# A change to a kernel

A Trainium2 kernel in raw Bass. Each change is traced through the code before it is run; then its result is given, and at the end why.

## The inputs

From the reference program:

~~~python
D_MODEL = 1024
BATCH = 1
SEQ = 512
DEPTH = 2
GRID_W = 64
CTX_LEN = 256
EPS = 1e-6
F_MIN = 1e-6
A_HEAD_DIM = 128
A_HEADS = D_MODEL // (2 * A_HEAD_DIM)
A_WIDTH = A_HEADS * A_HEAD_DIM
HGRN_CHUNK = 64
B_GROUPS = 4
B_WIDTH = D_MODEL - A_WIDTH
B_GROUP_DIM = B_WIDTH // B_GROUPS
B_CHUNK = 128
EV_IN = 5 * A_WIDTH + 2 * B_WIDTH
C_WIDTH = D_MODEL // 4
C_GROUPS = 4
C_GROUP_DIM = C_WIDTH // C_GROUPS
MLA_V_DIM = 128
MLA_HEADS = (D_MODEL - C_WIDTH) // MLA_V_DIM
MLA_NOPE = 128
MLA_ROPE = 64
MLA_QK = MLA_NOPE + MLA_ROPE
Q_LORA = 384
KV_LORA = 256
OD_IN = C_WIDTH + Q_LORA + KV_LORA + MLA_ROPE
ROPE_THETA = 10000.0
ATTN_BLOCK = 128
D_FF = 2816
CONV_W = 3
HEAD_DIM = 64
MIX_WIDTH = D_MODEL
A_HEADS_2 = MIX_WIDTH // 2 // HEAD_DIM
A_PATTERNS = ((128, 1), (512, 4), (2048, 16))
B_HEADS = MIX_WIDTH // 2 // (2 * HEAD_DIM)
C_HEADS = MIX_WIDTH // HEAD_DIM
C_KV_HEADS = C_HEADS // 4
C_HALF_WINDOW = 128
Q_BLOCK = 128
A_WIDTH_2 = A_HEADS_2 * HEAD_DIM
def setup_inputs(seed=0):
    out = dict(first_inputs(seed))
    for name, value in second_inputs(seed + 1).items():
        if name != "x":
            out[name + "_2"] = value
    return out
def setup_inputs(seed=0):
    import zlib
    import numpy as np
    out = dict(_drawn_inputs(seed))
    spreads = {}
    factors = {'ctx': 6.542,
     'norm_mix_w': 7.765,
     'norm_ffn_w': 6.514,
     'ev_onorm_w': 8.0,
     'ev_vnorm_w': 8.0,
     'ev_bs': 3.59,
     'od_qa_norm_w': 8.0,
     'od_w_qb': 2.852,
     'od_kva_norm_w': 8.0,
     'od_q_norm_w': 8.0,
     'od_k_norm_w': 8.0,
     'ffn_conv_b': 8.0,
     'ada_b_2': 4.487,
     'norm_g_2': 5.438,
     'diff_lq1_2': 8.0,
     'diff_lk1_2': 8.0,
     'diff_lq2_2': 8.0,
     'diff_lk2_2': 8.0,
     'diff_subln_g_2': 8.0,
     'c_sink_2': 5.434}
    for name, (base, spread) in spreads.items():
        noise = np.random.default_rng([zlib.crc32(name.encode()), seed]).standard_normal(out[name].shape)
        drawn = base * np.exp(spread * noise) if base else spread * noise
        out[name] = jnp.asarray(drawn.astype(out[name].dtype))
    for name, factor in factors.items():
        out[name] = (out[name] * factor).astype(out[name].dtype)
    return out
~~~

## The kernel

This version passes the check below. Parts that the changes do not touch are left out, as marked.

~~~python
from contextlib import ExitStack
import itertools
import numpy as np
import concourse.bass as bass
from concourse import mybir
F32 = mybir.dt.float32
F32R = mybir.dt.float32r
U32 = mybir.dt.uint32
ALU = mybir.AluOpType
ACT = mybir.ActivationFunctionType
AX = mybir.AxisListType
P = 128
D = 1024
KT = D // P
S = 512
CTX = 256
T = S + CTX
SEGS = [(0, S), (S, CTX)]
FF = 2816
FT = FF // P
# ... lines 21 to 39 left out
    at, out = 0, {}
# ... lines 41 to 54 left out
    up1=(2 * FT, D), down1=(FT, D), winE=(32, D), woutE=(8, D), winC=(20, D), woutC=(8, D),
)
SPLIT_BEFORE, _n = {}, 0
for _name, (_k, _) in SPLIT.items():
    SPLIT_BEFORE[_name] = _n
    _n += _k
B8 = tuple(range(8))
B5 = tuple(range(5))
V_RUNS = dict(
    win0=((6, 2, 4, 256, 12, 6),), win1=((6, 2, 4, 256, 12, 6),), wmlp=((2, 2, 4, 256, 4, 6), (4, 2, 4, 256, 7, 6)),
    winE=((8, 4, 2, 512, 8, 4), (20, 4, 2, 512, 20, 4)), winC=((10, 2, 4, 256, 10, 4),),
# ... lines 66 to 71 left out
SUMS = dict(
    adaT=(FIRST_MODS, (4, 5)), n0=(4, (0, 1, 2, 3)), win0=(19, B5), hgS0=(30, B5), hgK0=(14, (5,)), hgU0=(12, (6,)), ro0=(5, (5, 6)),
# ... lines 74 to 86 stand in the diff
    total, out = [0] * n_rings, {}
    for name, row in table.items():
# ... lines 89 to 94 left out
def bank_use(stage, k, loops=0):
# ... lines 96 to 105 left out
ADDED = ("n0", "n1", "n3", "n5", "n6")
PAIRED = (("n2", 0), ("n4", 0))
# ... lines 108 to 113 stand in the diff
BANDED_ORDER = [8 * a + r + 4 * x for a in range(2) for r in range(4) for x in range(2)]
class Step:
    def __init__(self, eng, sem):
        self.eng, self.sem, self.n = eng, sem, 0
    def mark(self, ins):
        self.n += 1
        ins.then_inc(self.sem, 1)
        return self.n
    def link(self, ins):
        self.eng.wait_ge(self.sem, self.mark(ins))
    def settle(self):
        if self.n:
            self.eng.wait_ge(self.sem, self.n)
# ... lines 127 to 133 left out
def two_blocks(nc, dram, out):
    with ExitStack() as ctx:
        def sb(name, *shape):
            return ctx.enter_context(nc.sbuf_tensor(name, [P, *shape], F32))
        def sem(name):
            return ctx.enter_context(nc.semaphore(name))
        ps = ctx.enter_context(nc.psum_tensor("ps", [P, 8, 512], F32))
        const, vecs = sb("const", CONST_N), sb("vecs", VECS_N)
        with nc.sbuf_tensor("residual_rounded", [P, KT * T], F32R) as place:
            XBR = place[:]
        XB = sb("XB", KT * T)
        mod = sb("mod", 2, 48, 2)
        mod2 = sb("mod2", 2, 24)
# ... lines 147 to 149 left out
        small = sb("small", 96)
        with nc.sbuf_tensor("squares_rounded", [P, NSQ, S], F32R) as place:
# ... lines 152 to 157 left out
        with nc.sbuf_tensor("added_rounded", [P, T], F32R) as place:
            SAR = place[:]
        SA = sb("SA", T)
        ARENA = 27292
        RING, HB = NSLOT * SLOT, KT * T
        def parts(name, at, *shape):
            with nc.sbuf_tensor(f"{name}_before", [P, at], F32), nc.sbuf_tensor(name, [P, *shape], F32R) as place:
                assert at + int(np.prod(shape)) <= RING + HB + ARENA
            return place[:]
# ... lines 167 to 175 stand in the diff
        IN_W0 = parts("in_parts_w0", ARENA_AT + WK_AT, 7, S)
        IN_R = parts("in_parts_r", ARENA_AT + WK_AT + 7 * S, 14, S)
# ... lines 178 to 191 left out
        arena = sb("arena", ARENA)
# ... lines 193 to 203 left out
        def carve(*shapes, at=0):
            views = []
            for shape in shapes:
                n = int(np.prod(shape))
                v = arena[:, at:at + n]
                if len(shape) > 1:
                    names = [f"d{i}" for i in range(len(shape))]
                    v = v.rearrange(f"p ({' '.join(names)}) -> p {' '.join(names)}",
                                    **dict(zip(names[1:], shape[1:])))
                views.append(v)
# ... lines 214 to 219 stand in the diff
        def tiles(flat, at, k, n):
# ... lines 221 to 225 left out
        bank_full = [sem(f"bank_full{b}") for b in B8]
        bank_free = [sem(f"bank_free{b}") for b in B8]
        part_hi, part_lo = sem("part_hi"), sem("part_lo")
        act_step, dve_step, pool_step = sem("act_step"), sem("dve_step"), sem("pool_step")
# ... lines 230 to 236 left out
        y_out = sem("y_out")
# ... lines 238 to 243 stand in the diff
        ada_row = sem("ada_row")
        x_in = sem("x_in")
        raw_full, raw_spent, down_spent = ([sem(f"{x}{p}") for p in range(2)] for x in ("raw_full", "raw_spent", "down_spent"))
# ... lines 247 to 251 left out
        def bank_ap(stage, k):
            return ps[:, bank_use(stage, k)[0], :]
        def open_bank(eng, stage, k, loops=0):
            b, used = bank_use(stage, k, loops)
            if not (isinstance(used, int) and used == 0):
                eng.wait_ge(bank_free[b], used)
            return ps[:, b, :]
        def sums_done(ins, stage, k):
            ins.then_inc(bank_full[bank_use(stage, k)[0]], 1)
        def await_sums(eng, stage, k, loops=0):
            b, used = bank_use(stage, k, loops)
            eng.wait_ge(bank_full[b], used + 1)
            return ps[:, b, :]
        def taken(ins, stage, k):
            ins.then_inc(bank_free[bank_use(stage, k)[0]], 1)
        def await_taken(eng, stage, k, loops=0):
            b, used = bank_use(stage, k, loops)
            eng.wait_ge(bank_free[b], used + 1)
        def await_all_taken(eng, stage, n=None):
            n = SUMS[stage][0] if n is None else n
            for k in range(max(0, n - len(SUMS[stage][1])), n):
                await_taken(eng, stage, k)
        def split_use(stage, k, pairs=0):
            n = SPLIT_BEFORE[stage] + k
            return n % 2, pairs + n // 2
        def load_split(eng, stage, k, row, pairs=0):
            p, used = split_use(stage, k, pairs)
            if not (isinstance(used, int) and used == 0):
                eng.wait_ge(raw_spent[p], used)
            L = SPLIT[stage][1]
            eng.dma_start(RAW[p][:, 0:L], dram[stage][row]).then_inc(raw_full[p], 16)
# ... lines 283 to 288 left out
        def down_sum(stage, m, s):
            x, y = divmod(m, KT // 2)
            return SUMS[stage][0] // 2 * x + (KT // 2 + y // 2 if s else y)
        def down_uses(stage, x, i):
            return DOWN_BEFORE[stage] + RUN // 2 * x + i + 1
        def v_chunk(stage, k):
            unended = 0
            for x, runs in V_RUNS.items():
                for run in runs:
                    first, n = run[0:2]
                    if x == stage and first <= k < first + n:
# ... lines 300 to 309 stand in the diff
                if c == RUN - 1:
# ... lines 311 to 317 stand in the diff
                await_sums(eng, stage, LAST_SUM[stage](k))
        def split_hi(stage, k, pairs=0, spent=None):
            p, used = split_use(stage, k, pairs)
            nc.scalar.wait_ge(raw_full[p], (used + 1) * 16)
            if spent:
                await_spent(nc.scalar, *spent)
            elif before(stage, k):
                await_spent(nc.scalar, *before(stage, k))
            L = SPLIT[stage][1] if k < SPLIT[stage][0] else D
            nc.scalar.activation(WH[p][:, 0:L], RAW[p][:, 0:L], ACT.Copy).then_inc(w_hi, 1)
        def split_lo(stage, k, pairs=0):
            p, _ = split_use(stage, k, pairs)
            L = SPLIT[stage][1]
            nc.gpsimd.wait_ge(w_hi, 2 * pairs + (SPLIT_BEFORE[stage] + k + 1))
            nc.gpsimd.tensor_tensor(WL[p][:, 0:L], RAW[p][:, 0:L], WH[p][:, 0:L].bitcast(F32), ALU.subtract)\
                .then_inc(raw_spent[p], 1)
        def await_parts(eng, stage, k, pairs=0):
            p, used = split_use(stage, k, pairs)
            eng.wait_ge(raw_spent[p], used + 1)
            return WH[p], WL[p]
# ... lines 338 to 364 left out
        def add_pairs(stage, k, tiles_):
            for j in tiles_:
                nc.gpsimd.wait_ge(sq_ready, square_no(stage, k, j) + 1)
                a, b = (square_at(stage, k, x) for x in (j - 1, j))
                nc.gpsimd.tensor_tensor(b, a, b, ALU.add).then_inc(sq_pair, 1)
# ... lines 370 to 377 left out
        def spread_sum(stage, k):
            return (stage, k) if stage == "nqk" else (stage, k + batch_of(stage, k) + 1)
# ... lines 380 to 395 left out
        def square(stage, k, j):
            to = square_place(nc.scalar, stage, k, j)
            nc.scalar.activation(to, ITEMS[stage][k][0][j], ACT.Square).then_inc(sq_ready, 1)
# ... lines 399 to 414 left out
        def mean(pe, stage, k, some=None):
# ... lines 416 to 484 left out
        def scale_tile(stage, k, j, tick=None):
# ... lines 486 to 496 left out
        def scale(stage, k):
            for j in range(len(ITEMS[stage][k][0])):
                scale_tile(stage, k, j)
        def await_scaled(eng, stage, k, j):
            if j == KT - 1:
                await_taken(eng, *spread_sum(stage, k))
            else:
                eng.wait_ge(t_ready, (KT - 1) * (PARTED[stage] + k) + j + 1)
        def shift_even(stage, k):
            _, _, _, dsts, shifts, _, _ = ITEMS[stage][k]
# ... lines 507 to 515 stand in the diff
                    ins = nc.scalar.activation(dsts[j], dsts[j], ACT.Identity, bias=shifts[j])
                ins.then_inc(h_hi, 1)
        def even_low(stage, k, j):
            _, _, _, dsts, shifts, highs, lows = ITEMS[stage][k]
# ... lines 520 to 522 left out
        def odd_low(stage, k, j):
            _, _, _, dsts, _, highs, lows = ITEMS[stage][k]
            nc.gpsimd.wait_ge(h_hi, KT * (PARTED[stage] + k) + j + 1)
            nc.gpsimd.tensor_tensor(lows[j], dsts[j], highs[j].bitcast(F32), ALU.subtract).then_inc(h_odd, 1)
        def scale_parted(stage, k):
# ... lines 528 to 533 stand in the diff
                    even_low(stage, k, j - 2)
# ... lines 535 to 540 stand in the diff
                x = X[s]
# ... lines 542 to 559 left out
        def split_features(pe, stage, c, sums, g, kt, width, src, segs, ready=None, loops=0, pairs=0):
# ... lines 561 to 609 left out
        def h_parts(norm):
            lo = LOW[LOW_AT[norm]]
            return lambda s, k: (HH[s][:, k, :], lo[s][:, k, :])
# ... lines 613 to 615 left out
        def h_there(pe, norm):
            return lambda s, k: pe.wait_ge(h_odd if k % 2 else h_even, (KT // 2) * (PARTED[norm] + s) + k // 2 + 1)
# ... lines 618 to 661 left out
        VSQ, = carve((24, P), at=4 * T)
# ... lines 663 to 668 stand in the diff
        hg_e = sem("hg_e")
# ... lines 670 to 682 left out
        STEPS = hgrn_steps()
# ... lines 684 to 729 left out
        G_BEFORE = (0, FT)
# ... lines 731 to 738 stand in the diff
            (2, S), (3, S), (2, T), (1, T), (6, S), (3, S), (6, T), (6, 6, P), (3, T), (3, 6, P), (S,), (S,))
# ... lines 740 to 763 left out
        (E_QA, E_KA, E_VA, E_QB, E_KB, E_VB, E_G, E_SP, E_T, E_BIAS) = carve(
            (4, S), (4, S), (4, 4, P), (4, S), (4, S), (4, 4, P), (8, S), (6, S), (2, 2, 4, P), (2, 2 * 896))
        (C_Q, C_K, C_V, C_G) = carve((8, S), (2, S), (4, 2, P), (8, S))
# ... lines 767 to 796 left out
        ITEMS = dict(
            n0=modulated(0, 0, (0, 1), "n0"), ro0=readout_items(0), ro1=readout_items(1), n1=modulated(0, 1, (0, 1), "n1"),
            n2=modulated(1, 0, (0, 1), "n2"), nlat=lat_items(), nqk=qk_items(), n3=modulated(1, 1, (0,), "n3"),
            n4=modulated2(0, "n4"), nB=subln_items(), n5=modulated2(1, "n5"), n6=final_items(),
        )
# ... lines 802 to 804 left out
        def means(pe, stage):
            before = ()
            for batch in batches(stage):
                for k in batch:
                    mean(pe, stage, k)
                for k in before:
                    spread(pe, stage, k)
                before = batch
            for k in before:
                spread(pe, stage, k)
# ... lines 815 to 829 left out
        def _(sp):
# ... lines 831 to 870 left out
            def tables(kind, pairs):
                for p in pairs:
                    pp = PAIRS_BEFORE[kind] + p
                    if pp >= 2:
                        k2 = kind if p >= 2 else "a" if kind == "b" else "b"
                        p2 = pp - 2 - PAIRS_BEFORE[k2]
                        await_taken(sp, k2 + "S", 8 * p2 + 7)
                    sp.dma_start(E_BIAS[:, pp % 2, 0:BIAS_PAIR[kind]], dram["bias_" + kind][p])\
                        .then_inc(e_bias[pp % 2], 16)
            for stage, (n, _) in SPLIT.items():
# ... lines 881 to 886 stand in the diff
                if n % 2:
# ... lines 888 to 900 stand in the diff
                    tables("a", range(2, 4))
# ... lines 902 to 912 left out
        def _(pe):
# ... lines 914 to 1045 left out
            def project_out(stage, hi, lo, segs, before):
                g = 0
                for c in range(KT):
                    g = split_features(pe, stage, c, stage, g, KT, P,
                                       lambda s, k: (seg_of(hi, k, s), seg_of(lo, k, s)), segs,
                                       ready=(lambda s, k: pe.wait_ge(y_lo, before + k + 1)) if c == 0 else None)
# ... lines 1052 to 1061 stand in the diff
                        wh, wl = await_parts(pe, down, k, pairs)
                        pe.wait_ge(g_lo, 2 * pairs + (G_BEFORE[l] + k + 1))
# ... lines 1064 to 1082 left out
                        if not stop:
                            ins.then_inc(down_spent[p], 1)
# ... lines 1085 to 1088 left out
                    with pe.Fori(0, RUN // 2 - 1) as i:
# ... lines 1090 to 1106 stand in the diff
                    mean(pe, "nlat", 0)
# ... lines 1108 to 1111 left out
            for c in range(9):
                split_features(pe, "qb", c, "qb", c, 3, P, lambda s, k: (QLH[:, k, :], QLL[:, k, :]), (0,),
                               ready=(lambda s, k: pe.wait_ge(lat_lo, k + 1)) if c == 0 else None)
# ... lines 1115 to 1201 left out
            for u in range(24 + 3):
# ... lines 1203 to 1207 left out
                    m_values(u - 3)
# ... lines 1209 to 1223 stand in the diff
                Q, K, VT = dict(a=(E_QA, E_KA, E_VA), b=(E_QB, E_KB, E_VB), c=(C_Q, C_K, C_V))[kind]
# ... lines 1225 to 1284 left out
            attention("a")
# ... lines 1286 to 1298 stand in the diff
            means(pe, "n6")
        @block.scalar
        def _(act):
            A = nc.scalar.activation
            act.wait_ge(const_in, 32)
            act.wait_ge(cs_ready, 1)
            A(cs[:, :, 0], V("c"), ACT.Silu).then_inc(cs_ready, 1)
# ... lines 1306 to 1454 left out
            def ffn(l, segs, after):
# ... lines 1456 to 1468 stand in the diff
                        p = split_use(down, RUN * x + c)[0]
                        A(GS[:, p, 0, :, 0:width], inner_pair(c, width, i), ACT.Copy).then_inc(g_hi, 1)
# ... lines 1471 to 1474 left out
                    if x:
                        load_table(ROOT)
                        for j in range(KT // 2):
                            await_taken(act, down, down_sum(down, j, 0))
                            square(after, 0, j)
                    with act.Fori(0, RUN // 2 - 1) as i:
                        for c in range(2, 4):
                            split_hi(down, RUN * x + c, i, (down, RUN * x + c - 2, i))
# ... lines 1483 to 1488 stand in the diff
                load_table(ROOT)
                for k in range(KT):
                    split_hi(stage, k + 2) if k + 2 < KT else after and split_hi(after, k + 2 - KT)
# ... lines 1492 to 1510 stand in the diff
            dst = [M_C[:, 0, :], M_C[:, 1, :]] + [M_QL[:, k, :] for k in range(3)]
            dst += [seg_of(M_KV, k, s) for k in range(2) for s in range(2)] + [seg_of(M_PE, 0, s) for s in range(2)]
# ... lines 1513 to 1522 stand in the diff
                if g == 1:
                    for j in range(NSQ, KT):
                        await_taken(act, "down0", down_sum("down0", j, 1))
# ... lines 1526 to 1602 left out
            await_all_taken(act, "mL")
# ... lines 1604 to 1621 stand in the diff
                    taken(A(E_G[:, g - 24, :], bank[:, :], ACT.Silu), "winE", g)
                elif dst[g]:
                    bank = await_sums(act, "winE", g)
# ... lines 1625 to 1654 left out
            await_all_taken(act, "bL")
            load_table(ROOT)
            roots("nB")
# ... lines 1658 to 1665 stand in the diff
                bank = await_sums(act, "winC", g)
                if g < 10:
                    to, scale = (C_Q[:, g, :], 0.125) if g < 8 else (C_K[:, g - 8, :], 1.0)
# ... lines 1669 to 1678 left out
        def _(pool):
# ... lines 1680 to 1737 left out
            parted = dict(up0="n1", winM="n2", up1="n3", winE="n4", winC="n5")
            for stage, (n, _) in SPLIT.items():
                if stage in ("win0", "win1", "wmlp"):
                    continue
                first = 0
                if stage in parted:
# ... lines 1744 to 1755 stand in the diff
                if stage == "kvb":
                    for c in range(2):
                        split_lo(stage, c)
                    await_all_taken(pool, "qb")
# ... lines 1760 to 1790 left out
        def _(dve):
# ... lines 1792 to 1982 left out
            def add_out(stage, segs, scalar, norm):
                for k in range(KT + 1):
# ... lines 1985 to 1990 left out
                                  stage, g)
# ... lines 1992 to 2010 stand in the diff
                            STT(FA[:, c, a + 1:a + n], bank[:, 0:n - 1], cw[:, bass.ds(i * 2 + c, 1)],
                                FA[:, c, a + 1:a + n], ALU.mult, ALU.add).then_inc(ffn_tap[c], 1)
# ... lines 2013 to 2026 stand in the diff
                        dve.wait_ge(g_hi, i * 2 + (G_BEFORE[l] + RUN * x + c + 1))
                        TT(GS[:, p, 1, :, 0:width], inner_pair(c, width, i), GS[:, p, 0, :, 0:width].bitcast(F32),
                           ALU.subtract).then_inc(g_lo, 1)
                    for c in range(2):
                        g_low(c)
                    with dve.Fori(0, RUN // 2 - 1) as i:
# ... lines 2033 to 2038 stand in the diff
                        for y in range(KT // 2):
                            m = KT // 2 * x + y
                            u = down_sum(down, m, s)
                            bank = await_sums(dve, down, u)[:, (y % per) * n:(y % per + 1) * n]
# ... lines 2043 to 2048 stand in the diff
                    TT(lo[:, k, :], y[:, k, 0:n], hi[:, k, :].bitcast(F32), ALU.subtract).then_inc(y_lo, 1)
            y_low(Y, YH0, YL0, T, 0)
            dve.wait_ge(x_in, 64)
# ... lines 2052 to 2060 stand in the diff
            for k in range(3):
# ... lines 2062 to 2122 left out
                    m_inverse((u - 5) // 4)
# ... lines 2124 to 2131 stand in the diff
                    taken(nc.vector.tensor_copy(v[:, j, :, :], bank[:, :].rearrange("p (q n) -> p q n", n=P)),
# ... lines 2133 to 2206 left out
            await_all_taken(dve, "winE")
# ... lines 2208 to 2210 left out
            await_all_taken(dve, "nB")
            TT(HL[:, 4:8, :], HL[:, 4:8, :], E_G[:, 4:8, :], ALU.mult).then_inc(y_ready, 1)
# ... lines 2213 to 2218 stand in the diff
                                            bank[:, :].rearrange("p (t q n) -> p t q n", t=2, q=2)), "winC", 10 + j)
            step.link(TS(SINKS, V("sink"), -1.0, None, ALU.mult))
            await_all_taken(dve, "winC")
# ... lines 2222 to 2275 left out
    pairs = lambda x: x.reshape(-1, 2, P, x.shape[-1]).transpose(0, 2, 1, 3).reshape(-1, P, 2 * x.shape[-1])
# ... lines 2277 to 2294 left out
        down = a["ffn_w_down"][l].reshape(FT, P, D)
# ... lines 2296 to 2314 left out
        for first, n, per, width, _, _ in runs:
# ... lines 2316 to 2356 left out
~~~

## The check

Each version is built for the chip and then run in the instruction-level simulator with its race detector on. The run must end, and the outputs must be finite and agree with the reference within bounds. A version can fail by a data race, a semaphore race, a deadlock, NaN or inf, wrong values, a read of memory that it has not written, or a refusal by the build. The simulator fills memory that was never written with NaN and refuses most reads of bytes that still belong to an earlier tile.

## Change 1, to the kernel above

~~~diff
--- before.py
+++ after.py
@@ -74,13 +74,13 @@
     win1=(19, B5), hgS1=(30, B5), hgK1=(14, (5,)), hgU1=(12, (6,)), ro1=(5, (5, 6)),
     wmlp=(14, B5), sv=(8, B8), wout0=(16, B8),
     n1=(4, B8), up0=(88, B8), down0=(12, B8),
-    n2=(4, (5, 6, 7)), winM=(11, B5), nlat=(6, (5, 6, 7)), qb=(9, B8), ropek=(1, (7,)), kvb=(24, B5), nqkM=(2, (5,)), nqk=(21, (6, 7)),
+    n2=(4, (5, 6)), n2d=(2, (7, 4)), winM=(11, B5), nlat=(6, (5, 6, 7)), qb=(9, B8), ropek=(1, (7,)), kvb=(24, B5), nqkM=(2, (5,)), nqk=(21, (6, 7)),
     fa=(4, (0, 1, 2, 3)), ropeq=(3, (0, 1, 2)), fb=(2, (3, 4)),
     mS=(24, (0, 2)), mT=(24, (4,)), mV=(6, (6,)), mL=(6, (7,)), woutM=(8, B8),
-    n3=(2, B8), up1=(44, (0, 1, 2, 3)), down1=(8, B8),
-    n4=(2, B8), winE=(32, B8), aS=(32, (0, 1, 2, 3)), aT=(32, (4, 5)), aV=(4, (6,)), aL=(4, (7,)),
+    n3=(2, (6, 7)), n3d=(2, (4, 5)), up1=(44, (0, 1, 2, 3)), down1=(8, B8),
+    n4=(2, (2, 3)), n4d=(2, (4, 5)), winE=(32, B8), aS=(32, (0, 1, 2, 3)), aT=(32, (4, 5)), aV=(4, (6,)), aL=(4, (7,)),
     bS=(32, (0, 1, 2, 3)), bT=(16, (4, 5)), bV=(4, (6,)), bL=(4, (7,)), nB=(5, B8), woutE=(8, B8),
-    n5=(2, B8), winC=(20, B8), cS=(64, (0, 1, 2, 3)), cT=(64, (4, 5)), cV=(8, (6,)), cL=(8, (7,)), woutC=(8, B8),
+    n5=(2, (6, 7)), n5d=(2, (4, 5)), winC=(20, B8), cS=(64, (0, 1, 2, 3)), cT=(64, (4, 5)), cV=(8, (6,)), cL=(8, (7,)), woutC=(8, B8),
     n6=(2, B8),
 )
 def uses(table, n_rings, ring):
@@ -108,6 +108,9 @@
 BATCHED = dict(ro0=(range(4),), ro1=(range(4),), nlat=(range(5),), nqk=(range(9), range(9, 21)), nB=(range(4),))
 RS_COLS = 48
 PARTED = dict(n0=0, n1=2, n2=4, n3=6, n4=7, n5=8)
+DEFERRED = dict(n2="winM", n3="up1", n4="winE", n5="winC")
+U_HALF = S // 2 + 2
+U_SIZE = KT * 2 * U_HALF
 PAIRS = dict(a=4, b=4, c=8)
 PAIRS_BEFORE = dict(a=0, b=4, c=8)
 UNITS_BEFORE = dict(a=0, b=16, c=32)
@@ -167,9 +170,12 @@
         H_AT, ARENA_AT = RING, RING + HB
         WHR, WLR = parts("w_high", 2 * D, 2, D), parts("w_low", 4 * D, 2, D)
         HH = (parts("h_high", H_AT, KT, S), parts("h_ctx_high", H_AT + KT * S, KT, CTX))
-        LOW_AT = dict(n1=24 * T, n2=15 * T, n3=24 * T, n4=32 * S, n5=32 * S)
+        LOW_AT = dict(n1=24 * T, n2=15 * T, n3=24 * T, n4=32 * S + 64, n5=32 * S + 64)
         LOW = {at: (parts(f"h_low{at}", ARENA_AT + at, KT, S), parts(f"h_ctx_low{at}", ARENA_AT + at + KT * S, KT, CTX))
                for at in sorted(set(LOW_AT.values()))}
+        U_AT = dict(n2=(24 * T, 24 * T + U_SIZE), n3=(16 * S, 16 * S + U_SIZE), n4=(24 * S, 32 * S + 64 + KT * S),
+                    n5=(16 * S, 16 * S + U_SIZE))
+        UNS = {x: [parts(f"unscaled{x}{j}", ARENA_AT + at, KT, 2, U_HALF) for j, at in enumerate(ats)] for x, ats in U_AT.items()}
         YH0, YL0 = (parts(f"y{x}_both", ARENA_AT + x * KT * T, KT, T) for x in (1, 2))
         YH, YLo = (parts(f"y{x}", ARENA_AT + x * KT * S, KT, S) for x in (0, 1))
         WK_AT = 18 * T
@@ -214,6 +220,7 @@
                 at += n
             assert at <= ARENA, at
             return views
+        ROW = SA[:, 0:S]
         XL = XB[:, 0:KT * S].rearrange("p (k n) -> p k n", k=KT)
         XC = XB[:, KT * S:].rearrange("p (k n) -> p k n", k=KT)
         X, H = (XL, XC), (HL, HC)
@@ -238,6 +245,7 @@
         h_ready = sem("h_ready")
         lb_step = sem("lb_step")
         out_done = sem("out_done")
+        u_hi, u_lo, u_row = sem("u_hi"), sem("u_lo"), sem("u_row")
         ada_early = [sem(f"ada_early{u}") for u in range(2 * FIRST_MODS)]
         ada_full = [sem(f"ada_full{c}") for c in range(ADA_SLOTS)]
         ada_half, ada_sums = sem("ada_half"), sem("ada_sums")
@@ -300,10 +308,10 @@
                         return run, k - first, k == first + n - 1, unended + k - first
                     unended += n - 1
             return None
-        def await_spent(eng, stage, k, pairs=0):
+        def await_spent(eng, stage, k, pairs=None):
             if stage[:2] == "up":
                 ns = SUMS[stage][0] // (2 * FT)
-                eng_loops = (FT // 2 - 1) if isinstance(pairs, int) and pairs == 0 else pairs
+                eng_loops = FT // 2 - 1 if pairs is None else pairs
                 await_sums(eng, stage, ns * (k % 4) + ns - 1, eng_loops)
             elif stage[:4] == "down":
                 x, c = divmod(k, RUN)
@@ -311,7 +319,7 @@
                     await_sums(eng, stage, SUMS[stage][0] // 2 * (x + 1) - 1)
                 else:
                     p = split_use(stage, k)[0]
-                    eng.wait_ge(down_spent[p], down_uses(stage, x, pairs + c // 2))
+                    eng.wait_ge(down_spent[p], down_uses(stage, x, (0 if pairs is None else pairs) + c // 2))
             elif v_chunk(stage, k) and not v_chunk(stage, k)[2]:
                 eng.wait_ge(v_spent, v_chunk(stage, k)[3] + 1)
             else:
@@ -507,9 +515,11 @@
             for j in range(0, KT, 2):
                 nc.scalar.wait_ge(h_even, KT // 2 * (PARTED[stage] + k) + j // 2 + 1)
                 nc.scalar.activation(dsts[j], dsts[j], ACT.Identity, bias=shifts[j]).then_inc(h_ready, 1)
-        def shift_high(stage, k):
+        def shift_high(stage, k, between=None):
             _, _, _, dsts, shifts, highs, _ = ITEMS[stage][k]
             for j in range(KT):
+                if between and j == 4:
+                    between()
                 await_scaled(nc.scalar, stage, k, j)
                 ins = nc.scalar.activation(highs[j], dsts[j], ACT.Identity, bias=shifts[j])
                 if j % 2:
@@ -528,6 +538,8 @@
             if stage != "n0":
                 invert(stage, k)
             for j in range(KT + 2):
+                if j == KT - 1 and k == 0 and stage in DEFERRED:
+                    row_copy(stage)
                 if j < KT:
                     scale_tile(stage, k, j)
                 if j >= 2 and j % 2 == 0:
@@ -535,6 +547,73 @@
         def odd_lows(stage, k):
             for j in range(1, KT, 2):
                 odd_low(stage, k, j)
+        def u_base(norm):
+            return (KT + 1) * list(DEFERRED).index(norm)
+        def u_shifts(norm):
+            at = dict(n2=mod[:, 1, 0:KT, 0:1], n3=mod[:, 1, 24:24 + KT, 0:1], n4=mod2[:, 0, 0:KT].unsqueeze(2),
+                      n5=mod2[:, 1, 0:KT].unsqueeze(2))
+            return at[norm].to_broadcast([P, KT, 2])
+        def halves(x):
+            return x.rearrange("p (b n) -> p b n", b=2)
+        def u_high(norm, tiles_):
+            srcs, _, gains = ITEMS[norm][0][0:3]
+            for k in tiles_:
+                if k == 0:
+                    nc.scalar.activation(UNS[norm][0][:, :, 0, S // 2:U_HALF], u_shifts(norm), ACT.Copy).then_inc(u_hi, 1)
+                nc.scalar.activation(UNS[norm][0][:, k, :, 0:S // 2], halves(srcs[k]), ACT.Identity, scale=gains[k])\
+                    .then_inc(u_hi, 1)
+        def u_low(norm, tiles_):
+            srcs, _, gains = ITEMS[norm][0][0:3]
+            for k in tiles_:
+                if k == 0:
+                    nc.vector.wait_ge(u_hi, u_base(norm) + 1)
+                    nc.vector.tensor_tensor(UNS[norm][1][:, :, 0, S // 2:U_HALF], u_shifts(norm),
+                                            UNS[norm][0][:, :, 0, S // 2:U_HALF].bitcast(F32), ALU.subtract).then_inc(u_lo, 1)
+                nc.vector.wait_ge(u_hi, u_base(norm) + k + 2)
+                nc.vector.scalar_tensor_tensor(UNS[norm][1][:, k, :, 0:S // 2], halves(srcs[k]), gains[k],
+                                               UNS[norm][0][:, k, :, 0:S // 2].bitcast(F32), ALU.mult, ALU.subtract)\
+                    .then_inc(u_lo, 1)
+        def row_copy(norm):
+            nc.vector.tensor_copy(ROW, bank_ap(*spread_sum(norm, 0))).then_inc(u_row, 1)
+        def unscaled_sums(pe, norm, x, between):
+            stage, (uh, ul) = DEFERRED[norm], UNS[norm]
+            wh, wl = await_parts(pe, stage, x)
+            banks = open_bank(pe, norm + "d", x), open_bank(pe, stage, x)
+            for k in range(KT):
+                if x == 0:
+                    pe.wait_ge(u_lo, u_base(norm) + k + 2)
+                cols = slice(k * P, (k + 1) * P)
+                for j, (w, u) in enumerate(((wh, uh), (wh, ul), (wl, uh))):
+                    begin, end = k == 0 and j == 0, k == KT - 1 and j == 2
+                    second = nc.tensor.matmul(banks[0][:, 0:S // 2], w[:, cols], u[:, k, 1, 0:S // 2], start=begin, stop=end)
+                    first = nc.tensor.matmul(banks[1][:, 0:U_HALF], w[:, cols], u[:, k, 0, :], start=begin, stop=end)
+                if k == KT - 1:
+                    sums_done(second, norm + "d", x)
+                    sums_done(first, stage, x)
+                for at, what in between:
+                    if at == k:
+                        what()
+        def unscaled_two(pe, norm):
+            if (norm, 0) in PAIRED:
+                unscaled_sums(pe, norm, 0, [(KT - 1, lambda: mean(pe, norm, 0, range(KT // 2 + 1, KT, 2)))])
+                unscaled_sums(pe, norm, 1, [(4, lambda: spread(pe, norm, 0))])
+            else:
+                unscaled_sums(pe, norm, 0, [(5, lambda: mean(pe, norm, 0))])
+                unscaled_sums(pe, norm, 1, [(1, lambda: spread(pe, norm, 0))])
+        def shift_col(x):
+            return small[:, 88 + x:89 + x]
+        def times_row(step, norm, x, to):
+            stage = DEFERRED[norm]
+            a, b = await_sums(nc.vector, stage, x), await_sums(nc.vector, norm + "d", x)
+            nc.vector.wait_ge(u_row, list(DEFERRED).index(norm) + 1)
+            step.mark(nc.vector.tensor_copy(shift_col(x), a[:, S // 2:S // 2 + 1]))
+            step.mark(nc.vector.tensor_tensor(to[:, 0:S // 2], a[:, 0:S // 2], ROW[:, 0:S // 2], ALU.mult))
+            taken(nc.vector.tensor_tensor(to[:, S // 2:S], b[:, 0:S // 2], ROW[:, S // 2:S], ALU.mult), norm + "d", x)
+            step.settle()
+            await_taken(nc.vector, norm + "d", x)
+        def scaled_sums(step, norm, x, to, scale_):
+            times_row(step, norm, x, to)
+            taken(nc.vector.tensor_scalar(to, to, shift_col(x), scale_, ALU.add, ALU.mult), DEFERRED[norm], x)
         def modulated(l, which, segs, parts_of):
             items = []
             for s in segs:
@@ -663,6 +742,7 @@
         VB4 = VB.rearrange("p (t q) n -> p t q n", q=4)
         ssq, rsq = small[:, 8:32], small[:, 32:56]
         G, FA = carve((FT, T), (2, T))
+        GATE, = carve((2, S), at=24 * T + KT * S)
         hg_q = sem("hg_q")
         hg_g = sem("hg_g")
         hg_b = sem("hg_b")
@@ -731,8 +811,9 @@
         DOWN_BEFORE = dict(down0=0, down1=RUN - 1)
         def inner_pair(c, width, i=0):
             flat = G.rearrange("p k n -> p (k n)")
-            two = flat[:, bass.ds(i * (4 * T) + c * 2 * T, 2 * T)] if not isinstance(i, int) else flat[:, c * 2 * T:(c + 1) * 2 * T]
-            return two.rearrange("p (k n) -> p k n", k=2)[:, :, 0:width]
+            n = 2 * width
+            two = flat[:, bass.ds(i * (2 * n) + c * n, n)] if not isinstance(i, int) else flat[:, c * n:(c + 1) * n]
+            return two.rearrange("p (k n) -> p k n", k=2)
         ffn_tap = [sem("ffn_tap0"), sem("ffn_tap1")]
         ffn_silu = [sem("ffn_silu0"), sem("ffn_silu1")]
         (M_C, M_QL, M_KV, M_PE, M_QN, M_QP, M_KN, M_V, M_P, M_T, M_COS, M_SIN) = carve(
@@ -881,6 +962,13 @@
                 if stage in ("win0", "win1", "wmlp"):
                     continue
                 first = 2 if stage in ("woutE", "woutC") else 0
+                if stage == "winE":
+                    with sp.Fori(0, 4) as i:
+                        for k in range(2):
+                            load_split(sp, stage, k, i * 2 + k, i)
+                    await_sums(sp, "winE", 1)
+                    tables("a", range(2))
+                    first = 8
                 with sp.Fori(first // 2, n // 2) as i:
                     for k in range(2):
                         load_split(sp, stage, k, i * 2 + k, i)
@@ -888,13 +976,11 @@
                     load_split(sp, stage, n - 1, n - 1)
                 if stage == "winM":
                     await_all_taken(sp, "down0")
+                    await_sums(sp, "winM", 1)
                     for name, to in (("cos", M_COS), ("sin", M_SIN)):
                         sp.dma_start(to, dram[name]).then_inc(m_tab, 16)
                     for name, to in (("cc", M_CC), ("dft", M_DFT)):
                         sp.dma_start(to, dram[name]).then_inc(m_dft, 16)
-                if stage == "down1":
-                    await_all_taken(sp, "up1")
-                    tables("a", range(2))
                 if stage == "winE":
                     for k in range(2):
                         load_split(sp, "woutE", k, k)
@@ -1052,10 +1138,15 @@
             def ffn(l, segs, norm, after):
                 up, down = f"up{l}", f"down{l}"
                 ns = len(segs)
-                with pe.Fori(0, FT // 2) as i:
+                if norm in DEFERRED:
+                    unscaled_two(pe, norm)
+                    for c in range(2, 4):
+                        split_features(pe, up, c, up, ns * c, KT, P, h_parts(norm), segs,
+                                       ready=h_there(pe, norm) if c == 2 else None)
+                with pe.Fori(norm in DEFERRED, FT // 2) as i:
                     for c in range(4):
                         split_features(pe, up, c, up, ns * c, KT, P, h_parts(norm), segs, loops=i, pairs=2 * i,
-                                       ready=h_there(pe, norm) if c == 0 else None)
+                                       ready=h_there(pe, norm) if c == 0 and norm not in DEFERRED else None)
                 for x in range(2):
                     def hidden(c, pairs, start, stop):
                         k = RUN * x + c
@@ -1090,17 +1181,15 @@
                         for c in range(2, 4):
                             hidden(c, i, False, False)
                     hidden(RUN - 1, 0, False, True)
-                mean(pe, after, 0, range(KT // 2 + 1, KT, 2))
             project_out("wout0", YH0, YL0, (0, 1), 0)
             means(pe, "n1")
             ffn(0, (0, 1), "n1", "n2")
-            spread(pe, "n2", 0)
-            g = 0
-            for c in range(8):
+            unscaled_two(pe, "n2")
+            mean(pe, "n2", 1)
+            g = 2
+            for c in range(2, 8):
                 g = split_features(pe, "winM", c, "winM", g, KT, P, h_parts("n2"), (0,) if c < 5 else (0, 1),
-                                   ready=h_there(pe, "n2") if c in (0, 5) else None)
-                if c == 1:
-                    mean(pe, "n2", 1)
+                                   ready=h_there(pe, "n2") if c in (2, 5) else None)
                 if c == 2:
                     spread(pe, "n2", 1)
                 if c == 5:
@@ -1209,15 +1298,14 @@
                 if u >= 6 and u % 4 == 2:
                     m_norms((u - 6) // 4)
             project_out("woutM", YH, YLo, (0,), 8)
-            means(pe, "n3")
             ffn(1, (0,), "n3", "n4")
-            spread(pe, "n4", 0)
-            for c in range(32):
+            unscaled_two(pe, "n4")
+            for c in range(2, 32):
                 if c // 4 in (2, 5):
                     split_values(pe, "winE", c, h_tok_parts("n4"))
                 else:
                     split_features(pe, "winE", c, "winE", c, KT, P, h_parts("n4"), (0,),
-                                   ready=h_there(pe, "n4") if c == 0 else None)
+                                   ready=h_there(pe, "n4") if c == 2 else None)
             await_all_taken(pe, "winE")
             def attention(kind):
                 n = 4 * PAIRS[kind]
@@ -1286,13 +1374,13 @@
             attention("b")
             means(pe, "nB")
             project_out("woutE", YH, YLo, (0,), 16)
-            means(pe, "n5")
-            for c in range(20):
+            unscaled_two(pe, "n5")
+            for c in range(2, 20):
                 if c in (10, 11):
                     split_values(pe, "winC", c, h_tok_parts("n5"))
                 else:
                     split_features(pe, "winC", c, "winC", c, KT, P, h_parts("n5"), (0,),
-                                   ready=h_there(pe, "n5") if c == 0 else None)
+                                   ready=h_there(pe, "n5") if c == 2 else None)
             await_all_taken(pe, "winC")
             attention("c")
             project_out("woutC", YH, YLo, (0,), 24)
@@ -1456,13 +1544,20 @@
                 up, down = f"up{l}", f"down{l}"
                 ns = len(segs)
                 width = sum(SEGS[s][1] for s in segs)
-                with act.Fori(0, FT // 2) as i:
+                def gate_pair(c, i, ahead_=True):
+                    if ahead_:
+                        split_hi(up, 2 * c + 2, 2 * i, (up, 2 * c, i))
+                    for x in range(ns):
+                        await_taken(act, up, 2 * ns * c + x, i)
+                    A(FA[:, c, 0:width], FA[:, c, 0:width], ACT.Silu).then_inc(ffn_silu[c], 1)
+                    if ahead_:
+                        split_hi(up, 2 * c + 3, 2 * i, (up, 2 * c + 1, i))
+                if l:
+                    gate_pair(0, 0, False)
+                    gate_pair(1, 0)
+                with act.Fori(l, FT // 2) as i:
                     for c in range(2):
-                        split_hi(up, 2 * c + 2, 2 * i, (up, 2 * c, i))
-                        for x in range(ns):
-                            await_taken(act, up, 2 * ns * c + x, i)
-                        A(FA[:, c, 0:width], FA[:, c, 0:width], ACT.Silu).then_inc(ffn_silu[c], 1)
-                        split_hi(up, 2 * c + 3, 2 * i, (up, 2 * c + 1, i))
+                        gate_pair(c, i)
                 await_all_taken(act, up)
                 for x in range(2):
                     def g_high(c, i=0):
@@ -1483,6 +1578,7 @@
                             g_high(c, i)
                     split_hi(down, RUN * x + RUN - 1)
                     g_high(RUN - 1)
+                u_high(after, range(KT // 2))
             act.wait_ge(y_ready, 1)
             y_high(Y, YH0, T)
             def out_squares(stage, norm, after, segs):
@@ -1492,19 +1588,30 @@
                     for s in range(segs):
                         await_taken(act, stage, segs * k + s)
                         square(norm, s, k)
+                    if norm in DEFERRED:
+                        u_high(norm, (k,))
                 for s in range(segs):
                     root(norm, s)
+            def down_squares(norm):
+                stage, down = DEFERRED[norm], dict(n2="down0", n4="down1")[norm]
+                split_hi(stage, 0)
+                for j in range(KT // 2, KT):
+                    if j == KT - 1:
+                        split_hi(stage, 1)
+                    await_taken(act, down, down_sum(down, j, 0))
+                    square(norm, 0, j)
+                    u_high(norm, (j,))
+                root(norm, 0)
+            def deferred_shift(norm):
+                stage = DEFERRED[norm]
+                split_hi(stage, 2, 0, (stage, 0, 0))
+                shift_high(norm, 0, lambda: split_hi(stage, 3, 0, (stage, 1, 0)))
             out_squares("wout0", "n1", "up0", 2)
             for s in range(2):
                 shift_high("n1", s)
             ffn(0, (0, 1), "n2")
-            split_hi("winM", 0)
-            split_hi("winM", 1)
-            for j in range(KT // 2, KT):
-                await_taken(act, "down0", down_sum("down0", j, 0))
-                square("n2", 0, j)
-            root("n2", 0)
-            shift_high("n2", 0)
+            down_squares("n2")
+            deferred_shift("n2")
             for j in range(NSQ):
                 await_taken(act, "down0", down_sum("down0", j, 1))
                 square("n2", 1, j)
@@ -1513,10 +1620,11 @@
             LAT_SQUARES = {2: [(0, 0)], 3: [(0, 1)], 4: [(0, 2)], 7: [(1, 0), (1, 1)], 8: [(2, 0), (2, 1)], 9: [(3, 0)], 10: [(4, 0)]}
             first_sum = {0: 0, 1: 1, 2: 2, 3: 3, 4: 4, 5: 5, 7: 6, 9: 7}
             for g, to in enumerate(dst):
-                if g in first_sum:
+                if first_sum.get(g, 0) >= 2:
                     ahead("winM", first_sum[g])
-                bank = await_sums(act, "winM", g)
-                taken(A(to, bank[:, 0:to.shape[-1]], ACT.Copy), "winM", g)
+                if g >= 2:
+                    bank = await_sums(act, "winM", g)
+                    taken(A(to, bank[:, 0:to.shape[-1]], ACT.Copy), "winM", g)
                 for k, j in LAT_SQUARES.get(g, ()):
                     await_taken(act, "winM", g)
                     square("nlat", k, j)
@@ -1604,18 +1712,13 @@
             await_all_taken(act, "fb")
             y_high(YM, YH, S)
             out_squares("woutM", "n3", "up1", 1)
-            shift_high("n3", 0)
+            deferred_shift("n3")
             ffn(1, (0,), "n4")
-            split_hi("winE", 0)
-            split_hi("winE", 1)
-            for j in range(KT // 2, KT):
-                await_taken(act, "down1", down_sum("down1", j, 0))
-                square("n4", 0, j)
-            root("n4", 0)
-            shift_high("n4", 0)
+            down_squares("n4")
+            deferred_shift("n4")
             dst = [(E_QA[:, k, :], 0.125) for k in range(4)] + [(E_KA[:, k, :], 1.0) for k in range(4)] + [None] * 4
             dst += [(E_QB[:, k, :], 0.125) for k in range(4)] + [(E_KB[:, k, :], 1.0) for k in range(4)] + [None] * 4
-            for g in range(32):
+            for g in range(2, 32):
                 ahead("winE", g)
                 if g >= 24:
                     bank = await_sums(act, "winE", g)
@@ -1658,8 +1761,8 @@
             act.wait_ge(y_ready, 2)
             y_high(HL, YH, S)
             out_squares("woutE", "n5", "winC", 1)
-            shift_high("n5", 0)
-            for g in range(20):
+            deferred_shift("n5")
+            for g in range(2, 20):
                 ahead("winC", g)
                 if g in (10, 11):
                     continue
@@ -1744,12 +1847,19 @@
                     first = 1
                     for k in range(2):
                         split_lo(stage, k)
-                    if (parted[stage], 0) in PAIRED:
-                        add_pairs(parted[stage], 0, range(KT // 2 + 1, KT, 2))
-                    odd_lows(parted[stage], 0)
+                        if (parted[stage], 0) in PAIRED:
+                            add_pairs(parted[stage], 0, (KT // 2 + 1 + 2 * k,))
+                    if parted[stage] in DEFERRED:
+                        first = 2
+                        for k in range(2):
+                            split_lo(stage, 2 + k)
+                            for j in range(4 * k + 1, 4 * k + 4, 2):
+                                odd_low(parted[stage], 0, j)
+                    else:
+                        odd_lows(parted[stage], 0)
                     if stage == "winM":
                         first = 3
-                        for k in range(2, 6):
+                        for k in range(4, 6):
                             split_lo(stage, k)
                     if len(ITEMS[parted[stage]]) == 2:
                         odd_lows(parted[stage], 1)
@@ -1992,19 +2102,26 @@
                     for s in segs:
                         if k >= 2:
                             add_square(norm, s, k - 1)
-            def ffn(l, segs):
+                    if norm in DEFERRED and k:
+                        u_low(norm, (k - 1,))
+            def ffn(l, segs, after):
                 up, down = f"up{l}", f"down{l}"
                 ns = len(segs)
+                inner, width = G.rearrange("p k n -> p (k n)"), sum(SEGS[s][1] for s in segs)
                 cw = V(f"cw{l}")
                 taps = l * (FT // 2) * 4
                 rounds = l * (FT // 2)
                 gate2 = lambda k, s: mod[:, l, 40 + k, s:s + 1]
-                with dve.Fori(0, FT // 2) as i:
-                    for c in range(2):
+                def gate_pair(c, i, unscaled=False):
                         g = 2 * ns * c
                         for x, s in enumerate(segs):
                             a, n = SEGS[s]
-                            bank = await_sums(dve, up, g + x, i)
+                            if unscaled:
+                                times_row(step, "n3", 0, GATE[:, 0, :])
+                                step.link(TS(GATE[:, 0, :], GATE[:, 0, :], shift_col(0), None, ALU.add))
+                                bank = GATE[:, 0, :]
+                            else:
+                                bank = await_sums(dve, up, g + x, i)
                             TS(FA[:, c, a:a + n], bank[:, 0:n], cw[:, bass.ds(i * 2 + (FT + c), 1)],
                                V(f"cb{l}")[:, bass.ds(i * 2 + c, 1)], ALU.mult, ALU.add).then_inc(ffn_tap[c], 1)
                             dve.wait_ge(ffn_tap[c], i * (2 * ns) + (taps + 2 * x + 1))
@@ -2013,14 +2130,23 @@
                             dve.wait_ge(ffn_tap[c], i * (2 * ns) + (taps + 2 * x + 2))
                             taken(STT(FA[:, c, a:a + n - 1], bank[:, 1:n], cw[:, bass.ds(i * 2 + (2 * FT + c), 1)],
                                       FA[:, c, a:a + n - 1], ALU.mult, ALU.add), up, g + x)
+                        if unscaled:
+                            times_row(step, "n3", 1, GATE[:, 1, :])
+                            dve.wait_ge(ffn_silu[c], i + (rounds + 1))
+                            taken(STT(inner[:, 0:S], GATE[:, 1, :], shift_col(1), FA[:, c, 0:S], ALU.add, ALU.mult), up, 1)
+                            return
                         dve.wait_ge(ffn_silu[c], i + (rounds + 1))
                         for x, s in enumerate(segs):
                             a, n = SEGS[s]
                             bank = await_sums(dve, up, g + ns + x, i)
-                            taken(TT(G.rearrange("p k n -> p (k n)")[:, bass.ds(i * (2 * T) + (c * T + a), n)],
+                            taken(TT(inner[:, bass.ds(i * (2 * width) + (c * width + a), n)],
                                      bank[:, 0:n], FA[:, c, a:a + n], ALU.mult), up, g + ns + x)
-                flat = G.rearrange("p k n -> p (k n)")
-                width = sum(SEGS[s][1] for s in segs)
+                if l:
+                    gate_pair(0, 0, True)
+                    gate_pair(1, 0)
+                with dve.Fori(l, FT // 2) as i:
+                    for c in range(2):
+                        gate_pair(c, i)
                 for x in range(2):
                     def g_low(c, i=0):
                         p = split_use(down, RUN * x + c)[0]
@@ -2033,6 +2159,8 @@
                         for c in range(2, 4):
                             g_low(c, i)
                     g_low(RUN - 1)
+                    if x:
+                        u_low(after, range(KT // 2))
                     for s in segs:
                         n = SEGS[s][1]
                         per = S // n
@@ -2043,6 +2171,10 @@
                             ins = STT(X[s][:, m, :], bank, gate2(m, s), X[s][:, m, :], ALU.mult, ALU.add)
                             if y % per == per - 1:
                                 taken(ins, down, u)
+                            if x and s == 0 and y:
+                                u_low(after, (m - 1,))
+                        if x and s == 0:
+                            u_low(after, (KT - 1,))
             def y_low(y, hi, lo, n, before):
                 for k in range(KT):
                     dve.wait_ge(y_hi, before + k + 1)
@@ -2052,9 +2184,11 @@
             add_out("wout0", (0, 1), lambda k, s: mod[:, 0, 16 + k, s:s + 1], "n1")
             for s in range(2):
                 scale_parted("n1", s)
-            ffn(0, (0, 1))
-            for s in range(2):
-                scale_parted("n2", s)
+            ffn(0, (0, 1), "n2")
+            scale_parted("n2", 0)
+            for c in range(2):
+                scaled_sums(step, "n2", c, M_C[:, c, :], 1.0)
+            scale_parted("n2", 1)
             invert("nlat", 0)
             for k in range(3):
                 scale_tile("nlat", 0, k, lat_scaled if k < 2 else None)
@@ -2124,8 +2258,10 @@
             y_low(YM, YH, YLo, S, 8)
             add_out("woutM", (0,), lambda k, s: mod[:, 1, 16 + k, s:s + 1], "n3")
             scale_parted("n3", 0)
-            ffn(1, (0,))
+            ffn(1, (0,), "n4")
             scale_parted("n4", 0)
+            for c in range(2):
+                scaled_sums(step, "n4", c, E_QA[:, c, :], 0.125)
             for v, g0 in ((E_VA, 8), (E_VB, 20)):
                 for j in range(4):
                     bank = await_sums(dve, "winE", g0 + j)
@@ -2213,6 +2349,8 @@
             y_low(HL, YH, YLo, S, 16)
             add_out("woutE", (0,), lambda k, s: mod2[:, 0, 16 + k:17 + k], "n5")
             scale_parted("n5", 0)
+            for c in range(2):
+                scaled_sums(step, "n5", c, C_Q[:, c, :], 0.125)
             for j in range(2):
                 bank = await_sums(dve, "winC", 10 + j)
                 taken(nc.vector.tensor_copy(C_V[:, 2 * j:2 * j + 2, :, :],
~~~

### Trace

1. The hunks, in order.
- `SUMS`: new stages n2d to n5d; n2 to n5 get new PSUM banks.
- `DEFERRED`, `U_HALF` = 258, `U_SIZE` = 8·2·258 = 4128.
- `LOW_AT` n4 and n5 move by 64; `UNS` is placed in the arena, F32R.
- `ROW = SA[:, 0:S]`; semaphores `u_hi`, `u_lo`, `u_row`.
- `await_spent`: `pairs=None` is told apart from 0.
- `shift_high(between)`; `row_copy` inside `scale_parted`.
- New helpers `u_high`, `u_low`, `row_copy`, `unscaled_sums`, `times_row`, `scaled_sums`.
- `GATE` at 24T + KT·S; `inner_pair` is packed by `width`.
- SP: `tables("a")` moves; cos, sin, cc and dft wait for winM sum 1.
- PE: `unscaled_two` replaces the first two chunks, four times.
- ACT: `gate_pair`, `down_squares`, `deferred_shift`; two evacuations dropped in each of winM, winE and winC.
- Pool: `split_lo`, `add_pairs`, `odd_low` reordered.
- DVE: `u_low`, `scaled_sums`, the unscaled `gate_pair`.

2. Arena extents, in words, limit 27292. n2: 18432, 22560, end 26688; `LOW` n2 is 11520 to 17664. n3: 8192, 12320, end 16448, after `YH` and `YLo` (0 to 8192). n4: 12288 to 16416, then `LOW` 16448 to 20544, then 20544 to 24672. Does the n4 high part meet `G` during down1? Packed `G` is 22·512 = 11264, below 12288. For l = 0, `G` and `FA` end at 24·768 = 18432, where n2 starts. n5: 8192 to 16448, touching but not entering `LOW`. `GATE` is 22528 to 23552, after the used 4096 words of `LOW` n3. All fit.

3. Counts on `u_hi` and `u_lo`. Each norm gives 1 + 8 increments, and `u_base` steps by 9. `u_low` tile k waits `u_base + k + 2`: 2 for n2 tile 0, 9 for tile 7, 11 for n3 tile 0. PE waits the same numbers on `u_lo`. Each semaphore has one incrementing engine. Deadlock in down? ACT runs `u_high(after, range(4))` at the end of `ffn`; DVE's `u_low(after, range(4))` follows `g_low(RUN - 1)`, then adds tile 4 without needing ACT, and `u_low(4)` follows tile 5's add. ACT's `u_high(4)` needs `await_taken` on tile 4's sum. `split_hi(stage, 0)` comes first in `down_squares` and needs PE only. No cycle arises here.

4. Bank counts. For `winE` 0 and 1, `scaled_sums` supplies the `taken` that ACT dropped. For `up1` 0 the third tap supplies it, for `up1` 1 the final `STT`. `times_row` frees each `d` bank. winM 0 and 1 use banks 0, 1 and n2d banks 7, 4; winE 0, 1 and n4d 4, 5, with n4 on 2, 3. Every accumulation group has its own bank while `mean` and `spread` are interleaved. The body of `bank_use` is left out.

5. `await_spent` with explicit 0. `(up1, 0, 0)` now waits for trip 0's sum, not trip 10's. `before(stage, k)` is left out. For l = 0 the loop passes `i`, as before. `h_there` is dropped inside the `up1` loop and made once at c = 2. This closes.

6. Uninitialised columns. `UNS[..][:, k, 1, 256:258]` is never written; the matmul reads `u[:, k, 1, 0:S // 2]` only. Block 0 gets its two shift columns at k = 0. `first` writes 258 columns, under 512. The arithmetic is (W·(gain·x))·row + W·shift, matching scale then shift.

7. Reuse of the arena after the `UNS` reads. `E_BIAS` starts at (24 + 8 + 6 + 4... counted: 24·512 = 12288 for the six operands, `E_G` to 16384, `E_SP` to 19456, `E_T` to 21504, `E_BIAS` 21504 to 25088. It overlaps the n4 low part; `await_sums(sp, "winE", 1)` orders the table DMA after the last matmul that reads it. `E_G` writes wait for sum 24 and later. `M_COS` starts at 1024 + 1536 + 1536 + 768 + 3072 + 1536 + 4608 + 4608 + 2304 + 2304 = 23296, inside n2; `await_sums(sp, "winM", 1)` covers it. `u_high("n5")` writes 8192 onward, where `E_KB` to `E_G` lay; DVE's `TT(HL..., E_G)` signals `y_ready`, which ACT awaits before `y_high`. These are ordered.

8. `ROW` is `SA[:, 0:S]`. The passing code opens `added_rounded` as `SAR` (F32R), closes it, then allocates `SA` of the same size: one place under two names. `ADDED = ("n0", "n1", "n3", "n5", "n6")` names the norms whose squares are summed there. `row_copy` writes it with a plain fp32 `tensor_copy`. Who else touches these bytes? For n3, `add_square` on DVE writes them in `add_out`, PE's `mean` reads them, and the chain mean sum, `root`, `invert`, `spread` and `scale_tile`, `row_copy` orders the overwrite after that read, provided `scale_tile` awaits the spread sum; that body is left out. The next `add_square` is n3's after n2's `times_row`, n5's after n4's, n6's after n5's, each separated by `step.settle()` and `await_taken`. For n2 segment 1, `mean(pe, "n2", 1)` follows `unscaled_two`; n2 is not in `ADDED`, and what it reads is left out. Whether the build accepts an fp32 writer under the name `SA` next to F32R readers under `SAR`, the Trainium skill does not say; no printed line fails.

9. The bank read by `row_copy`. It stands at j = 7, before `scale_tile(stage, 0, 7)`, which `await_scaled` shows to be the instruction that frees the spread bank. The copy signals `u_row` only, and DVE waits on `u_row` later, in `times_row`. So the bank's release comes from the instruction after the copy, with no wait between. Who writes that bank next? n2's spread for k = 0 is sum 1, bank 6; sum 3 is again bank 6, `spread(pe, "n2", 1)` at c = 2 of winM. Its `open_bank` waits for `bank_free[6]` from tile 7's scale. Is there another path through `u_row`? Chunk c = 2 needs `h_there` up to tile 7 and bank 2. `h_even` comes from `even_low`, still ahead of `times_row`. The spread also needs `root("n2", 1)` on ACT, which needs no `times_row`. But it also needs `invert("n2", 1)`, which DVE issues in `scale_parted("n2", 1)` after `times_row` has waited on `u_row`, so PE's write does not rest on DVE's queue order alone. The Trainium skill, "PSUM — Partial Sum Buffer", states that VectorE's queue is strict FIFO and that an engine-attached increment fires on completion; a later read of the same bank on that queue therefore trails the copy's read. So the wait on `bank_free[6]`, raised by tile 7's scale, orders PE's write after the copy's read.

10. Same-engine hazards on DVE. "VectorE: DVE Perf Modes" warns that read-after-write needs a semaphore. `u_low` reads `srcs[k]` = X tile written by DVE, but waits on `u_hi`, which ACT raised after `await_taken` on that add. `shift_col` and `to` are settled before use. `GATE[:, 0, :]` is linked before the taps. `shift_col(x)` rewritten in the next norm follows many waits. `small[:, 88:90]` lies within 96; other users are left out.

11. Operands. `times_row` has one PSUM input per instruction. `scalar_tensor_tensor` has 3-D patterns in SBUF, all from partition 0. `Fori(True, 11)` starts at 1. No GpSimd operand is in PSUM.

12. Weighing. No printed line gives a certain fault. The riskiest access is `row_copy`'s PSUM read, closed by `taken` on the following tile-7 scale in FIFO order; next come `SA` aliasing and unseen arena layouts. The forecast is a pass, with a data race as the likeliest alternative.

Verdict before the run: it passes the check (chance of passing: 57 in 100).

### Result

The version passed the check. It also gave the right result on a Trainium2 chip.

## Why change 1 passed

A near version failed with a data race:

~~~text
RaceCondition: Single-core race (core 0)
WRITE(arena) without proper synchronization with prior op READ(arena) which is DVE instruction #994, but this WRITE is only synchronized with DVE instructions through #993.
[cut]
~~~

From that version to this one:

~~~diff
--- before.py
+++ after.py
@@ -743,5 +743,5 @@
         ssq, rsq = small[:, 8:32], small[:, 32:56]
         G, FA = carve((FT, T), (2, T))
-        GATE, = carve((S,), at=24 * T + KT * S)
+        GATE, = carve((2, S), at=24 * T + KT * S)
         hg_q = sem("hg_q")
         hg_g = sem("hg_g")
@@ -2118,7 +2118,7 @@
                             a, n = SEGS[s]
                             if unscaled:
-                                times_row(step, "n3", 0, GATE)
-                                step.link(TS(GATE, GATE, shift_col(0), None, ALU.add))
-                                bank = GATE
+                                times_row(step, "n3", 0, GATE[:, 0, :])
+                                step.link(TS(GATE[:, 0, :], GATE[:, 0, :], shift_col(0), None, ALU.add))
+                                bank = GATE[:, 0, :]
                             else:
                                 bank = await_sums(dve, up, g + x, i)
@@ -2132,7 +2132,7 @@
                                       FA[:, c, a:a + n - 1], ALU.mult, ALU.add), up, g + x)
                         if unscaled:
-                            times_row(step, "n3", 1, GATE)
+                            times_row(step, "n3", 1, GATE[:, 1, :])
                             dve.wait_ge(ffn_silu[c], i + (rounds + 1))
-                            taken(STT(inner[:, 0:S], GATE, shift_col(1), FA[:, c, 0:S], ALU.add, ALU.mult), up, 1)
+                            taken(STT(inner[:, 0:S], GATE[:, 1, :], shift_col(1), FA[:, c, 0:S], ALU.add, ALU.mult), up, 1)
                             return
                         dve.wait_ge(ffn_silu[c], i + (rounds + 1))
~~~

The tightest place is the unscaled `gate_pair` on VectorE. The third tap, `taken(STT(FA[:, c, a:a + n - 1], bank[:, 1:n], ...), up, g + x)`, reads the gate row and signals only `bank_free`. Next comes `times_row(step, "n3", 1, ...)`. Its waits before the first write are two `await_sums` and `u_row`, none raised by that tap; `dve.wait_ge(ffn_silu[c], ...)`, which covers the tap through ScalarE's `await_taken`, comes after.

With one `GATE` of S words, that call overwrote what the tap read. The message fits: a write of `arena` synchronized only through DVE #993 against the read #994, which points to the third tap, since the first two are covered by the `ffn_tap` waits and the two versions differ only in `GATE`. The rule comes from the message: here the detector wants a wait or an explicit drain between VectorE's read and its later write of the same bytes; queue order does not count. The Trainium skill, "VectorE: DVE Perf Modes", measures only read-after-write; no chip run of the near version is shown.

`GATE, = carve((2, S), at=24 * T + KT * S)` removes the reuse: chunk 0 uses words 22528 to 23040, chunk 1 uses 23040 to 23552. The later rewrite of `FA[:, 0]`, which the final `STT` reads, comes in the first loop trip, after `gate_pair(1, 0)`, whose `ffn_tap[1]` waits are raised by VectorE instructions later than that `STT`.

The trace in hindsight. Step 10 checked only read-after-write on `GATE` and never asked why `GATE` has two rows, so the write-after-read that broke the near version went untraced; step 2 gave only the extent. Steps 3, 6 and 7 carried the forecast.

One claim in step 3 is false: `split_hi(stage, 0)` does not need PE only, since it first waits on `raw_full[p]`, raised by the DMA of `load_split`, which itself waits on GpSimd's `raw_spent[p]`. The run ended, so no cycle arose from it. The extents in steps 2 and 7 recount correctly.

Steps 4, 5, 8 and 9 rested on left-out lines (`bank_use`, `before`, `scale_tile`). The result settles step 8's doubt on `SA` and shows no race reported for step 9's `row_copy`; the closing line is not printed.

To carry over. When a change runs one helper twice in a row on VectorE into a scratch buffer in raw Bass, and the last reader of the first result is on VectorE too, check that before the second call's first write VectorE drains or waits on a semaphore raised by that reader, by a later VectorE compute instruction, or by another engine after it has waited for one of these, or that the calls use separate rows.
